# A change to a kernel

A Trainium2 kernel in Tile for eight cores. Each change is traced through the code before it is run; then its result is given, and at the end why.

## The inputs

From the reference program:

~~~python
D_MODEL = 1024
BATCH = 1
SEQ = 2048
DEPTH = 1
CTX_LEN = 256
GRID_W = 64
HG_HEADS = 8
HG_HEAD_DIM = 128
HG_WIDTH = HG_HEADS * HG_HEAD_DIM
CONV_GROUPS = 8
CONV_WIDTH = 1024
CONV_K = 3
MIX_WIDTH = HG_WIDTH + CONV_WIDTH
HG_COLS = 5 * HG_WIDTH
CONV_COLS = 4 * CONV_WIDTH
IN_COLS = HG_COLS + CONV_COLS
CHUNK = 64
EPS = 1e-6
kernel_name = 'hymba_hgrn2_shortconv_prefix_dit'
_drawn_inputs = setup_float32
def setup_float32(seed: int = 0) -> dict:
    key = jax.random.key(0)
    ks = jax.random.split(key, 13)
    f32 = jnp.float32
    x = jax.random.normal(ks[0], (BATCH, SEQ, D_MODEL), f32)
    c = jax.random.normal(ks[1], (BATCH, D_MODEL), f32)
    ctx = jax.random.normal(ks[2], (BATCH, CTX_LEN, D_MODEL), f32)
    c_ctx = jax.random.normal(ks[3], (D_MODEL,), f32)
    norm_w = 1.0 + 0.02 * jax.random.normal(ks[4], (DEPTH, D_MODEL), f32)
    w_ada = 0.5 * D_MODEL ** -0.5 * jax.random.normal(ks[5], (DEPTH, D_MODEL, 3 * D_MODEL), f32)
    b_ada = 0.02 * jax.random.normal(ks[6], (DEPTH, 3 * D_MODEL), f32)
    w_in = D_MODEL ** -0.5 * jax.random.normal(ks[7], (DEPTH, D_MODEL, IN_COLS), f32)
    hg_lb_logits = 0.1 * jax.random.normal(ks[8], (2, DEPTH + 1, HG_WIDTH), f32)
    hg_onorm_w = 1.0 + 0.02 * jax.random.normal(ks[9], (DEPTH, HG_HEAD_DIM), f32)
    conv_w = CONV_K ** -0.5 * jax.random.normal(ks[10], (DEPTH, CONV_K, CONV_WIDTH), f32)
    w_out = MIX_WIDTH ** -0.5 * jax.random.normal(ks[11], (DEPTH, MIX_WIDTH, D_MODEL), f32)
    final_norm_w = 1.0 + 0.02 * jax.random.normal(ks[12], (D_MODEL,), f32)
    return {'x': x, 'c': c, 'ctx': ctx, 'c_ctx': c_ctx, 'norm_w': norm_w, 'w_ada': w_ada,
            'b_ada': b_ada, 'w_in': w_in, 'hg_lb_logits': hg_lb_logits, 'hg_onorm_w': hg_onorm_w,
            'conv_w': conv_w, 'w_out': w_out, 'final_norm_w': final_norm_w}
def setup_float32(seed=0):
    import zlib
    import numpy as np
    out = dict(_drawn_inputs(seed))
    spreads = {}
    factors = {'ctx': 64.0,
     'c_ctx': 64.0,
     'norm_w': 6.53,
     'b_ada': 2.905,
     'hg_lb_logits': 33.684,
     'hg_onorm_w': 64.0,
     'final_norm_w': 8.357}
    for name, (base, spread) in spreads.items():
        noise = np.random.default_rng([zlib.crc32(name.encode()), seed]).standard_normal(out[name].shape)
        drawn = base * np.exp(spread * noise) if base else spread * noise
        out[name] = __import__('jax').numpy.asarray(drawn.astype(out[name].dtype))
    for name, factor in factors.items():
        out[name] = (out[name] * factor).astype(out[name].dtype)
    return out
def setup_inputs():
    return {k: jnp.asarray(v).astype(jnp.bfloat16) for k, v in setup_float32(0).items()}
~~~

## The kernel

This version passes the check below. Lines that stand in the diff are not repeated here, as marked.

~~~python
from concourse import mybir
import concourse.bass as bass
from concourse.masks import make_identity
from concourse.libnrt import (
    PhysicalAddress,
    get_dma_mask_from_physical,
    logical_to_physical_core_id,
)
BF = mybir.dt.bfloat16
F32 = mybir.dt.float32
I32 = mybir.dt.int32
U16 = mybir.dt.uint16
A = mybir.AluOpType
AF = mybir.ActivationFunctionType
EPS = 1e-6
MESH = ("core_a", "core_b", "hbm")
GROUPS = [list(range(8))]
def input_shard_spec():
    return {
        "w_ada": (None, None, MESH),
        "b_ada": (None, MESH),
        "hg_lb_logits": (None, None, MESH),
        "conv_w": (None, None, MESH),
    }
def kernel(tc, ins, outs):
    nc = tc.nc
    out = outs[0]
    V, G, S, PE, SY = nc.vector, nc.gpsimd, nc.scalar, nc.tensor, nc.sync
    pid = SY.partition_id()
# ... lines 30 to 67 stand in the diff
        identf = cst.tile([128, 128], F32, name="identf")
        V.tensor_copy(out=identf[:], in_=ident[:])
        ones = cst.tile([128, 128], BF, name="ones")
        V.memset(ones[:], 1.0)
        onesf = cst.tile([128, 128], F32, name="onesf")
        V.memset(onesf[:], 1.0)
        epst = cst.tile([128, 1], F32, name="epst")
        V.memset(epst[:], EPS)
        mhalf = cst.tile([128, 4], F32, name="mhalf")
        V.memset(mhalf[:], -0.5)
        ip = cst.tile([128, 32], I32, name="ip")
        it = cst.tile([128, 32], I32, name="it")
        G.iota(ip[:], pattern=[[0, 32]], base=0, channel_multiplier=1)
        G.iota(it[:], pattern=[[1, 32]], base=0, channel_multiplier=0)
        V.tensor_scalar(out=ip[:], in0=ip[:], scalar1=31, scalar2=None, op0=A.bitwise_and)
        V.tensor_tensor(out=ip[:], in0=ip[:], in1=it[:], op=A.bitwise_xor)
# ... lines 84 to 96 stand in the diff
                          rhs=sc[:, :, k], start=(k == 0), stop=(k == 7))
        ada1 = cst.tile([128, 3, 2], F32, name="ada1")
# ... lines 99 to 109 stand in the diff
        for v in range(2):
            V.scalar_tensor_tensor(out=gs[:, v, :], in0=adav[:, v, 8:16], scalar=1.0,
                                   in1=cols[:, 16:24], op0=A.add, op1=A.mult)
            V.tensor_copy(out=sh[:, v, :], in_=adav[:, v, 0:8])
        fa = cst.tile([128, 2], F32, name="fa")
        fb = cst.tile([128, 2], F32, name="fb")
        nfb = cst.tile([128, 2], F32, name="nfb")
        dl = cst.tile([128, 2], F32, name="dl")
        lg = cols[:, 24:28].rearrange("p (a b) -> p a b", b=2)
        V.tensor_tensor(out=dl[:], in0=lg[:, :, 0], in1=lg[:, :, 1], op=A.subtract)
        S.activation(out=dl[:], in_=dl[:], func=AF.Tanh, scale=0.5)
# ... lines 121 to 158 stand in the diff
        for h in range(3):
            n = NCH[h]
            T.append([cst.tile([128, 2, 128 >> l, n], F32, name=f"T{h}{l}", tag=f"T{n}_{l}", bufs=2 if l == 7 else 1) for l in range(8)])
            th.append([T[h][0][:, d] for d in range(2)])
            T16.append([cst.tile([128, 2, 128 >> l, n], BF, name=f"Tb{h}{l}", tag=f"Tb{n}_{l}") for l in range(7)])
            K.append(cst.tile([128, 2, 128, n], BF, name=f"K{h}"))
            VT.append(cst.tile([128, n, 128], BF, name=f"VT{h}"))
# ... lines 166 to 187 stand in the diff
            for d in range(2):
                V.tensor_scalar(out=T16[h][0][:, d], in0=th[h][d], scalar1=fb[:, d:d + 1],
                                scalar2=fa[:, d:d + 1], op0=A.mult, op1=A.add)
                V.tensor_scalar(out=K[h][:, d], in0=th[h][d], scalar1=nfb[:, d:d + 1],
                                scalar2=fb[:, d:d + 1], op0=A.mult, op1=A.add)
                G.tensor_scalar(out=th[h][d], in0=th[h][d], scalar1=fb[:, d:d + 1],
                                scalar2=fa[:, d:d + 1], op0=A.mult, op1=A.add)
            for l in range(7):
                src = T[h][l][:].rearrange("p d (b e) c -> p (d b) e c", e=2)
                G.tensor_tensor(out=T[h][l + 1][:].rearrange("p d b c -> p (d b) c"),
                                in0=src[:, :, 0, :], in1=src[:, :, 1, :], op=A.mult)
                if l < 6:
                    G.tensor_copy(out=T16[h][l + 1][:], in_=T[h][l + 1][:])
        def scale_blocks(h, l, arr, d, e):
            n, c = NCH[h], 1 << l
            x = arr[:, :, :, :].rearrange("p m (b e i) c -> p m b e i c", e=2, i=c)
            t = T16[h][l][:].rearrange("p d (b e) c -> p d b e c", e=2)
            dT, dA = d
            nb = 64 >> l
            a = x[:, dA, :, e]
            V.tensor_tensor(out=a, in0=a,
                            in1=t[:, dT, :, 1 - e, :].unsqueeze(2).broadcast_to([128, nb, c, n]), op=A.mult)
        def update(h, l):
            scale_blocks(h, l, K[h], (0, 0), 0)
            scale_blocks(h, l, K[h], (1, 1), 1)
            if h < 2:
                scale_blocks(h, l, Q[h], (0, 1), 1)
                scale_blocks(h, l, Q[h], (1, 0), 0)
        def interleaved(arr, l, j, ch):
            c = 1 << l
            full = arr[:]
            pstride = full.ap[0][0]
            off = full.offset + (32 * j) * 8 + ch
            return bass.AP(full.tensor, off, [[pstride, 128], [2 * c * 8, 16 // c], [128 * 8 + c * 8, 2], [8, c]])
# ... lines 222 to 228 stand in the diff
                            [[full.ap[0][0], 128], [2 * c * 8, 64 // c], [128 * 8 + c * 8, 2], [1, 8 * c]]))
            return x
        At = []
        def intra(h):
# ... lines 233 to 241 stand in the diff
                    PE.matmul(ps[b, 32 * ch:32 * ch + 32], lhsT=kd[:, b, ch], rhs=q[h][:, b, ch],
                              start=True, stop=True, tile_position=(0, 32 * j))
            S.activation(out=D[:].rearrange("p c t -> p (c t)"), in_=ps[:, 0:256], func=AF.Copy)
# ... lines 245 to 251 stand in the diff
                        PE.matmul(ps[32 * j:32 * j + 32, 32 * ch:32 * ch + 32], lhsT=x[:, 32 * j:32 * j + 32, ch],
                                  rhs=interleaved(Q[h], l, j, ch), start=True, stop=True, tile_position=(0, 32 * j))
                V.copy_predicated(out=D[:], mask=masks[:, l, :].unsqueeze(1).broadcast_to([128, 8, 32]),
                                  data=ps[:, 0:256].rearrange("p (c t) -> p c t", t=32))
                update(h, l)
# ... lines 257 to 263 stand in the diff
                    o = slice(32 * (j ^ 1), 32 * (j ^ 1) + 32)
                    PE.matmul(ps[b, 32 * ch:32 * ch + 32], lhsT=K[h][:, j & 1, b, ch], rhs=Q[h][:, (j & 1) ^ 1, o, ch],
                              start=True, stop=True, tile_position=(0, 32 * j))
            for j in range(4):
                b = slice(32 * j, 32 * j + 32)
# ... lines 269 to 275 stand in the diff
                    e = j // 2
                    o = slice(64 * (1 - e), 64 * (1 - e) + 64)
                    PE.matmul(ps[b, 64 * ch:64 * ch + 64], lhsT=K[h][:, e, b, ch], rhs=Q[h][:, 1 - e, o, ch],
                              start=True, stop=True, tile_position=(0, 32 * j))
            for e in range(2):
                b = slice(64 * e, 64 * e + 64)
                o = slice(64 * (1 - e), 64 * (1 - e) + 64)
                S.activation(out=at[b, :, o], in_=ps[b, :].rearrange("p (c t) -> p c t", t=64), func=AF.Copy)
            update(h, 6)
        KT = [cst.tile([128, 2, n, 128], BF, name=f"KT{h}", tag=f"KT{n}", bufs=1 if n == 2 else 2) for h, n in enumerate(NCH)]
# ... lines 286 to 350 stand in the diff
            a = [wk.tile([128, 8, 64], BF, name=f"cva{t}", tag=f"cva{t}", bufs=1) for t in range(3)]
            for t in range(3):
# ... lines 353 to 463 stand in the diff
~~~

## The check

Each version is built for the chip and then run in the instruction-level simulator with its race detector on. The run must end, and the outputs must be finite and agree with the reference within bounds. A version can fail by a data race, a semaphore race, a deadlock, NaN or inf, wrong values, a read of memory that it has not written, or a refusal by the build. The simulator fills memory that was never written with NaN and refuses most reads of bytes that still belong to an earlier tile. Tile gives a tile its slot at its first write; tiles of one tag take their slots in the order in which the code first writes them, while other ready work may be reordered; a deadlock over slots is found when the kernel is built. The race detector takes semaphore waits and drains, with what follows from them, as order. Queue order serves between TensorE's matmuls and transposes, except in the row-tile case below; on another engine it does not order a compute instruction's write after an earlier compute instruction's read, whatever the distance. It also counts as data races, when nothing orders them, two engines on one PSUM bank and 32-partition quadrant, reads included; two matmuls from different row tiles of one tiling mode into one bank and quadrant; and two Pool instructions in which different Q7 cores both read or both write the same 16 partitions, the cores being counted from each operand's start partition. A wait on an engine's compute instruction covers its earlier compute instructions. Most reads of SBUF or PSUM bytes last written under another tensor's name are refused, padding included.

## Change 1, to the kernel above

~~~diff
--- before.py
+++ after.py
@@ -30,38 +30,35 @@
     with (
         tc.sbuf_pool(name="cst", bufs=1) as cst,
         tc.sbuf_pool(name="wk", bufs=1) as wk,
-        tc.psum_pool(name="psum", bufs=8) as pp,
+        tc.psum_pool(name="psum", bufs=2) as pp,
     ):
-        def bank(dt=F32, n=512):
-            return pp.tile([128, n], dt, name="ps", tag="ps")
+        def bank(tag, name, dt=F32, n=512):
+            return pp.tile([128, n], dt, name=name, tag=tag)
         rows = cst.tile([35, 128], BF, name="rows")
-        def rowload(lo, n, src):
-            SY.dma_start(out=rows[lo:lo + n, :], in_=src)
-        rowload(0, 8, ins["c"][0].rearrange("(k p) -> k p", p=128))
-        rowload(8, 8, ins["c_ctx"][:].rearrange("(k p) -> k p", p=128))
-        rowload(32, 3, ins["b_ada"][0].rearrange("(k p) -> k p", p=128))
-        rowload(16, 8, ins["norm_w"][0].rearrange("(k p) -> k p", p=128))
-        rowload(24, 4, ins["hg_lb_logits"][:, :, :].rearrange("a b p -> (a b) p"))
-        rowload(28, 3, ins["conv_w"][0])
-        rowload(31, 1, ins["hg_onorm_w"][:, :])
-        wada = cst.tile([128, 8, 384], BF, name="wada", tag="ycv")
+        S.dma_start(out=rows[0:8, :], in_=ins["c"][0].rearrange("(k p) -> k p", p=128))
+        SY.dma_start(out=rows[8:16, :], in_=ins["c_ctx"][:].rearrange("(k p) -> k p", p=128))
+        wada = cst.tile([128, 8, 384], BF, name="wada", tag="ycv0")
         S.dma_start(out=wada[:], in_=ins["w_ada"][0].rearrange("(k p) c -> p k c", p=128))
-        xg = [cst.tile([128, 4, 1024], BF, name=f"xg{g}", tag="xg", bufs=4) for g in range(5)]
+        SY.dma_start(out=rows[32:35, :], in_=ins["b_ada"][0].rearrange("(k p) -> k p", p=128))
+        G.dma_start(out=rows[16:24, :], in_=ins["norm_w"][0].rearrange("(k p) -> k p", p=128))
+        G.dma_start(out=rows[24:28, :], in_=ins["hg_lb_logits"][:, :, :].rearrange("a b p -> (a b) p"))
+        G.dma_start(out=rows[28:31, :], in_=ins["conv_w"][0])
+        G.dma_start(out=rows[31:32, :], in_=ins["hg_onorm_w"][:, :])
+        xo = [cst.tile([128, 1024], BF, name=f"xo{h}") for h in range(2)]
+        xc = cst.tile([32, 1024], BF, name="xc", tag="xc")
+        for h in range(2):
+            for gg in range(2):
+                SY.dma_start(out=xo[h][64 * gg:64 * gg + 64, :],
+                             in_=ins["x"][0, bass.ds(pid * 64 + 512 * (2 * h + gg), 64), :])
+        SY.dma_start(out=xc[:], in_=ins["ctx"][0, bass.ds(pid * 32, 32), :])
         W = [cst.tile([128, 8, 128], BF, name=f"W{j}", tag=f"W{j}") for j in range(9)]
         wv = ins["w_in"][0].rearrange("(k p) (j c) -> p j k c", p=128, j=9)
-        def load_x(g):
-            for i in range(4 * g, min(4 * g + 4, 18)):
-                src = ins["x"][0, i * 128:(i + 1) * 128, :] if i < 16 else \
-                    ins["ctx"][0, (i - 16) * 128:(i - 15) * 128, :]
-                SY.dma_start(out=xg[g][:, i % 4, :], in_=src)
-        def load_w(j):
+        wo = [None] + [cst.tile([128, 4, 1024], BF, name=f"wo{q_}") for q_ in range(1, 4)]
+        def load_w(j, after=None):
+            if after is not None:
+                V.tensor_copy(out=W[j][0:1, 0, 0:1], in_=after)
             SY.dma_start(out=W[j][:], in_=wv[:, j, :, bass.ds(pid * 128, 128)])
-        load_x(0)
-        for j in (2, 3, 0, 1):
-            load_w(j)
-        for g in range(1, 5):
-            load_x(g)
-        for j in (6, 5, 7, 8, 4):
+        for j in (2, 3):
             load_w(j)
         ident = cst.tile([128, 128], BF, name="ident")
         make_identity(nc, ident[:])
@@ -84,13 +81,13 @@
         masks = cst.tile([128, 5, 32], U16, name="masks")
         for l in range(5):
             V.tensor_scalar(out=masks[:, l, :], in0=ip[:], scalar1=float(1 << l), scalar2=None, op0=A.is_ge)
-        pcol = bank(BF, 1024)
+        pcol = bank("tp", "pcol", BF, 1024)
         PE.transpose(pcol[:, 0:35], rows[:, :], ident[0:35, 0:35])
         cols = cst.tile([128, 35], F32, name="cols")
         V.tensor_copy(out=cols[:], in_=pcol[:, 0:35])
         sc = cst.tile([128, 2, 8], BF, name="sc")
         S.activation(out=sc[:].rearrange("p a k -> p (a k)"), in_=pcol[:, 0:16], func=AF.Silu)
-        pada = bank()
+        pada = bank("tp", "pada")
         for b in range(3):
             for k in range(8):
                 PE.matmul(pada[:, 2 * b:2 * b + 2], lhsT=wada[:, k, b * 128:(b + 1) * 128],
@@ -99,11 +96,12 @@
         ada = cst.tile([128, 8, 6], F32, name="ada")
         V.tensor_tensor(out=ada1[:], in0=pada[:, 0:6].rearrange("p (b v) -> p b v", b=3),
                         in1=cols[:, 32:35].unsqueeze(2).broadcast_to([128, 3, 2]), op=A.add)
-        with tc.collective(replica_groups=GROUPS, shared_outs=[ada[:]], sems=1) as cc:
-            (rs,) = cc.sems
-            inc = cc.remote_dma_broadcast_einops(
-                ada[:], ada1[:].rearrange("p b v -> p (b v)"), remote_sem=rs, repeat="R p f -> S p R f")
-            cc.wait_inc(rs, inc, acquire=[ada[:]])
+        hT = [cst.tile([128, 8, 512 if g < 4 else 256], BF, name=f"hT{g}", tag=f"hT{g}") for g in range(5)]
+        acc = tc.collective(replica_groups=GROUPS, shared_outs=[ada[:]] + [t[:] for t in hT], sems=6)
+        cc = acc.__enter__()
+        inc = cc.remote_dma_broadcast_einops(
+            ada[:], ada1[:].rearrange("p b v -> p (b v)"), remote_sem=cc.sems[5], repeat="R p f -> S p R f")
+        cc.wait_inc(cc.sems[5], inc, acquire=[ada[:]])
         adav = ada[:].rearrange("p r (b v) -> p v (r b)", v=2)
         gs = cst.tile([128, 2, 8], F32, name="gs")
         sh = cst.tile([128, 2, 8], F32, name="sh")
@@ -121,38 +119,51 @@
         V.tensor_scalar(out=fb[:], in0=dl[:], scalar1=-0.25, scalar2=0.25, op0=A.mult, op1=A.add)
         V.tensor_scalar(out=nfb[:], in0=dl[:], scalar1=0.25, scalar2=-0.25, op0=A.mult, op1=A.add)
         V.tensor_scalar(out=fa[:], in0=dl[:], scalar1=0.25, scalar2=0.75, op0=A.mult, op1=A.add)
-        hT = cst.tile([128, 8, 2304], BF, name="hT", tag="hT")
-        ssq = cst.tile([128, 20], F32, name="ssq")
-        rr = cst.tile([128, 20], F32, name="rr")
+        ssq = cst.tile([128, 3], F32, name="ssq")
+        rr = cst.tile([128, 3], F32, name="rr")
         junk = cst.tile([128, 1024], BF, name="junk")
-        def prep(g):
-            n = 4 if g < 4 else 2
-            v = 0 if g < 4 else 1
-            for i in range(4 * g, 4 * g + n):
-                S.activation(out=junk[:], in_=xg[g][:, i % 4, :], func=AF.Square, accum_out=ssq[:, i:i + 1])
-            sl = slice(4 * g, 4 * g + n)
-            G.tensor_scalar(out=rr[:, sl], in0=ssq[:, sl], scalar1=1.0 / 1024, scalar2=EPS, op0=A.mult, op1=A.add)
-            G.tensor_tensor(out=rr[:, sl], in0=rr[:, sl], in1=mhalf[:, 0:n], op=A.pow)
-            dg = wk.tile([128, 4, 128], BF, name="dg", tag="dg", bufs=2)
-            for i in range(n):
-                V.tensor_scalar(out=dg[:, i, :], in0=ident[:], scalar1=rr[:, 4 * g + i:4 * g + i + 1],
-                                scalar2=None, op0=A.mult)
+        hs = [cst.tile([128, 2, 8, 64], BF, name=f"hs{h}", tag=f"hs{h}") for h in range(2)] + [cst.tile([128, 8, 32], BF, name="hs2")]
+        def stats(h):
+            n = 128 if h < 2 else 32
+            x = (xo + [xc])[h]
+            S.activation(out=junk[0:n, :], in_=x[:], func=AF.Square, accum_out=ssq[0:n, h:h + 1])
+            sl = slice(h, h + 1)
+            G.tensor_scalar(out=rr[0:n, sl], in0=ssq[0:n, sl], scalar1=1.0 / 1024, scalar2=EPS, op0=A.mult, op1=A.add)
+            G.tensor_tensor(out=rr[0:n, sl], in0=rr[0:n, sl], in1=mhalf[0:n, 0:1], op=A.pow)
+            dg = wk.tile([128, 128], BF, name="dg", tag="dg", bufs=2)
+            V.tensor_scalar(out=dg[0:n, 0:n], in0=ident[0:n, 0:n], scalar1=rr[0:n, sl], scalar2=None, op0=A.mult)
+            pts = []
+            for b in range(2):
+                pt = bank("pj" if h == 0 else "cj" if h == 1 else "tp", f"pt{h}b{b}")
+                for k in range(4):
+                    PE.matmul(pt[:, k * n:(k + 1) * n], lhsT=x[:, (4 * b + k) * 128:(4 * b + k + 1) * 128],
+                              rhs=dg[0:n, 0:n], start=True, stop=True)
+                pts.append(pt)
+            return pts
+        def evac(h, pts):
+            n, v = (128, 0) if h < 2 else (32, 1)
             for k in range(8):
-                pt = bank()
-                for i in range(n):
-                    PE.matmul(pt[:, i * 128:(i + 1) * 128], lhsT=xg[g][:, i, k * 128:(k + 1) * 128],
-                              rhs=dg[:, i, :], start=True, stop=True)
-                o = hT[:, k, 512 * g:512 * g + 128 * n]
+                i = pts[k // 4][:, (k % 4) * n:(k % 4 + 1) * n]
+                if h < 2:
+                    i = i.rearrange("p (g t) -> p g t", g=2)
+                    o = hs[h][:, :, k, :]
+                else:
+                    o = hs[h][:, k, :]
                 if k % 2 == 0:
-                    V.tensor_scalar(out=o, in0=pt[:, 0:128 * n], scalar1=gs[:, v, k:k + 1],
+                    V.tensor_scalar(out=o, in0=i, scalar1=gs[:, v, k:k + 1],
                                     scalar2=sh[:, v, k:k + 1], op0=A.mult, op1=A.add)
                 else:
-                    S.activation(out=o, in_=pt[:, 0:128 * n], func=AF.Identity,
-                                 scale=gs[:, v, k:k + 1], bias=sh[:, v, k:k + 1])
-        def proj(j, t0, n):
-            ps = bank()
+                    S.activation(out=o, in_=i, func=AF.Identity, scale=gs[:, v, k:k + 1], bias=sh[:, v, k:k + 1])
+        def share(g):
+            src = hs[g // 2][:, g % 2] if g < 4 else hs[2][:]
+            return cc.remote_dma_broadcast_einops(hT[g][:], src, remote_sem=cc.sems[g], repeat="R p k t -> S p k (R t)")
+        def arrive(g, inc):
+            cc.wait_inc(cc.sems[g], inc, acquire=[hT[g][:]])
+        def proj(j, g, tag):
+            n = 512 if g < 4 else 256
+            ps = bank(tag, f"pj{j}g{g}")
             for k in range(8):
-                PE.matmul(ps[:, 0:n], lhsT=W[j][:, k, :], rhs=hT[:, k, t0:t0 + n], start=(k == 0), stop=(k == 7))
+                PE.matmul(ps[:, 0:n], lhsT=W[j][:, k, :], rhs=hT[g][:, k, :], start=(k == 0), stop=(k == 7))
             return ps
         NCH = (8, 8, 2)
         th, T, T16, K, Q, q, VT = [], [], [], [], [], [], []
@@ -166,22 +177,25 @@
             if h < 2:
                 Q.append(cst.tile([128, 2, 128, n], BF, name=f"Q{h}"))
                 q.append(cst.tile([128, 128, n], BF, name=f"q{h}", tag="q", bufs=2))
-        def hproj(g):
-            h, c0 = (g // 2, 4 * (g % 2)) if g < 4 else (2, 0)
-            n = 4 if g < 4 else 2
-            t0 = 512 * g
+        def place(g):
+            return (g // 2, 4 * (g % 2), 4) if g < 4 else (2, 0, 2)
+        def zproj(g):
+            h, c0, n = place(g)
             for d in range(2):
-                ps = proj(2 + d, t0, 128 * n)
+                ps = proj(2 + d, g, "pj")
                 S.activation(out=th[h][d][:, :, c0:c0 + n].rearrange("p t c -> p c t"),
                              in_=ps[:, 0:128 * n].rearrange("p (c t) -> p c t", t=128), func=AF.Tanh, scale=0.5)
-            if g < 4:
-                ps = proj(0, t0, 512)
-                S.activation(out=q[h][:, :, c0:c0 + n].rearrange("p t c -> p c t"),
-                             in_=ps[:].rearrange("p (c t) -> p c t", t=128), func=AF.Copy)
-            ps = bank()
+        def qproj(g):
+            h, c0, n = place(g)
+            ps = proj(0, g, "pj")
+            S.activation(out=q[h][:, :, c0:c0 + n].rearrange("p t c -> p c t"),
+                         in_=ps[:].rearrange("p (c t) -> p c t", t=128), func=AF.Copy)
+        def vproj(g):
+            h, c0, n = place(g)
+            ps = bank("pj", f"pj1g{g}")
             for i in range(n):
                 for k in range(8):
-                    PE.matmul(ps[:, i * 128:(i + 1) * 128], lhsT=hT[:, k, t0 + 128 * i:t0 + 128 * i + 128],
+                    PE.matmul(ps[:, i * 128:(i + 1) * 128], lhsT=hT[g][:, k, 128 * i:128 * i + 128],
                               rhs=W[1][:, k, :], start=(k == 0), stop=(k == 7))
             S.activation(out=VT[h][:, c0:c0 + n, :].rearrange("p c v -> p (c v)"), in_=ps[:, 0:128 * n], func=AF.Copy)
         def fprep(h):
@@ -222,7 +236,7 @@
         def merged(arr, l):
             c = 1 << l
             full = arr[:]
-            x = wk.tile([128, 128, 8], BF, name="X", tag="X", bufs=1)
+            x = cst.tile([128, 128, 8], BF, name="X", tag="hs0")
             V.tensor_copy(
                 out=x[:].rearrange("p (b e i) c -> p b e (i c)", e=2, i=c),
                 in_=bass.AP(full.tensor, full.offset,
@@ -233,9 +247,9 @@
             At.append(cst.tile([128, 8, 128], BF, name=f"At{h}"))
             at = At[h]
             D = wk.tile([128, 8, 32], BF, name="D", tag="D", bufs=2)
-            kd = wk.tile([128, 128, 8], BF, name="kd", tag="kd", bufs=1)
+            kd = cst.tile([128, 128, 8], BF, name="kd", tag="xc")
             V.tensor_tensor(out=kd[:], in0=K[h][:, 0], in1=K[h][:, 1], op=A.add)
-            ps = bank()
+            ps = bank("lv", f"lvd{h}")
             for ch in range(8):
                 for j in range(4):
                     b = slice(32 * j, 32 * j + 32)
@@ -245,7 +259,7 @@
             V.tensor_tensor(out=Q[h][:, 1], in0=q[h][:], in1=T16[h][0][:, 0], op=A.mult)
             V.tensor_tensor(out=Q[h][:, 0], in0=q[h][:], in1=T16[h][0][:, 1], op=A.mult)
             for l in range(5):
-                ps = bank()
+                ps = bank("lv", f"lv{l}h{h}")
                 x = merged(K[h], l)
                 for ch in range(8):
                     for j in range(4):
@@ -257,7 +271,7 @@
             for j in range(4):
                 b = slice(32 * j, 32 * j + 32)
                 V.tensor_copy(out=at[b, :, b], in_=D[b, :, :])
-            ps = bank()
+            ps = bank("lv", f"lv5h{h}")
             for ch in range(8):
                 for j in range(4):
                     b = slice(32 * j, 32 * j + 32)
@@ -269,7 +283,7 @@
                 o = slice(32 * (j ^ 1), 32 * (j ^ 1) + 32)
                 S.activation(out=at[b, :, o], in_=ps[b, 0:256].rearrange("p (c t) -> p c t", t=32), func=AF.Copy)
             update(h, 5)
-            ps = bank()
+            ps = bank("lv", f"lv6h{h}")
             for ch in range(8):
                 for j in range(4):
                     b = slice(32 * j, 32 * j + 32)
@@ -286,65 +300,75 @@
         def ktrans(h):
             n = NCH[h]
             for d in range(2):
-                ps = bank(BF, 1024)
+                ps = bank("tp", f"kt{h}{d}", BF, 1024)
                 for ch in range(n):
                     PE.transpose(ps[:, ch * 128:(ch + 1) * 128], K[h][:, d, :, ch], ident[:])
                 S.activation(out=KT[h][:, d].rearrange("p c k -> p (c k)"), in_=ps[:, 0:128 * n], func=AF.Copy)
-        St = [cst.tile([128, 16, 128], BF, name=f"St{d}") for d in range(2)]
+        St = [[cst.tile([128, 8, 128], BF, name=f"St{d}{h}") for h in range(2)] for d in range(2)]
         sctx = cst.tile([128, 2, 128], BF, name="sctx")
-        def umm(d, cidx):
-            h, ch = (2, cidx - 16) if cidx >= 16 else (cidx // 8, cidx % 8)
-            ps = bank()
-            PE.matmul(ps[:, 0:128], lhsT=KT[h][:, d, ch, :], rhs=VT[h][:, ch, :], start=True, stop=True)
-            return ps, T[h][7][:, d, 0, ch:ch + 1]
-        def states():
+        def state(d, c):
+            return St[d][c // 8][:, c % 8, :]
+        def ubank(d, chunks):
+            ps = bank(("tp", "pj")[d], f"u{d}c{chunks[0]}")
+            for i, c in enumerate(chunks):
+                h, ch = (2, c - 16) if c >= 16 else (c // 8, c % 8)
+                PE.matmul(ps[:, 128 * i:128 * i + 128], lhsT=KT[h][:, d, ch, :], rhs=VT[h][:, ch, :], start=True, stop=True)
+            return ps
+        def decay(d, c):
+            h, ch = (2, c - 16) if c >= 16 else (c // 8, c % 8)
+            return T[h][7][:, d, 0, ch:ch + 1]
+        def ctx_states():
             for d in range(2):
-                first, second = ((16, 17), (17, 16))[d]
-                ps, _ = umm(d, first)
+                order = ((16, 17), (17, 16))[d]
+                ps = ubank(d, order)
                 V.tensor_copy(out=sctx[:, d, :], in_=ps[:, 0:128])
-                ps, t = umm(d, second)
-                V.scalar_tensor_tensor(out=St[d][:, 0 if d == 0 else 15, :], in0=sctx[:, d, :], scalar=t,
-                                       in1=ps[:, 0:128], op0=A.mult, op1=A.add)
-            for s in range(15):
-                for d in range(2):
-                    c = s if d == 0 else 15 - s
+                V.scalar_tensor_tensor(out=state(d, 0 if d == 0 else 15), in0=sctx[:, d, :], scalar=decay(d, order[1]),
+                                       in1=ps[:, 128:256], op0=A.mult, op1=A.add)
+        def chain(plan):
+            banks = [ubank(d, ch) for d, ch in plan]
+            for i in range(4):
+                for (d, ch), ps in zip(plan, banks):
+                    c = ch[i]
                     nx = c + 1 if d == 0 else c - 1
-                    ps, t = umm(d, c)
-                    V.scalar_tensor_tensor(out=St[d][:, nx, :], in0=St[d][:, c, :], scalar=t,
-                                           in1=ps[:, 0:128], op0=A.mult, op1=A.add)
-        yhg = cst.tile([128, 2048], BF, name="yhg")
-        ycv = cst.tile([128, 2048], BF, name="ycv", tag="ycv")
-        sg = [cst.tile([128, 1024], BF, name=f"sg{h}", tag="q", bufs=2) for h in range(2)]
+                    if 0 <= nx <= 15:
+                        V.scalar_tensor_tensor(out=state(d, nx), in0=state(d, c), scalar=decay(d, c),
+                                               in1=ps[:, 128 * i:128 * i + 128], op0=A.mult, op1=A.add)
+        yhg = [cst.tile([128, 8, 128], BF, name=f"yhg{h}") for h in range(2)]
+        ycv = [cst.tile([128, 8, 128], BF, name=f"ycv{h}", tag=f"ycv{h}") for h in range(2)]
+        sg = [cst.tile([128, 512], BF, name=f"sg{g}", tag=f"sg{g}") for g in range(4)]
+        def slot(y, g):
+            return y[g // 2][:, :, 64 * (g % 2):64 * (g % 2) + 64]
+        def byrank(a):
+            return a.rearrange("p (r i) -> p r i", i=64)
         def outputs(g):
             h, c0 = g // 2, 4 * (g % 2)
-            po = bank()
+            po = bank("lv", f"po{g}")
             for i in range(4):
                 ch, c = c0 + i, 4 * g + i
                 o = po[:, i * 128:(i + 1) * 128]
                 PE.matmul(o, lhsT=VT[h][:, ch, :], rhs=At[h][:, ch, :], start=True, stop=False)
-                PE.matmul(o, lhsT=St[0][:, c, :], rhs=Q[h][:, 1, :, ch], start=False, stop=False)
-                PE.matmul(o, lhsT=St[1][:, c, :], rhs=Q[h][:, 0, :, ch], start=False, stop=True)
+                PE.matmul(o, lhsT=state(0, c), rhs=Q[h][:, 1, :, ch], start=False, stop=False)
+                PE.matmul(o, lhsT=state(1, c), rhs=Q[h][:, 0, :, ch], start=False, stop=True)
             sq = wk.tile([128, 512], BF, name="sq", tag="sq", bufs=1)
             S.activation(out=sq[:], in_=po[:], func=AF.Square)
-            p2 = bank()
+            p2 = bank("lv", f"pss{g}")
             PE.matmul(p2[:], lhsT=ones[:], rhs=sq[:], start=True, stop=True)
-            ln = wk.tile([128, 512], F32, name="ln", tag="ln", bufs=1)
+            ln = cst.tile([128, 512], F32, name="ln", tag="xc")
             S.activation(out=ln[:], in_=p2[:], func=AF.Ln, scale=1.0 / 128, bias=epst[:, 0:1])
             rs_ = wk.tile([128, 512], BF, name="rs_", tag="rs_", bufs=1)
             S.activation(out=rs_[:], in_=ln[:], func=AF.Exp, scale=-0.5)
             y1 = wk.tile([128, 512], BF, name="y1", tag="y1", bufs=1)
             V.scalar_tensor_tensor(out=y1[:], in0=po[:], scalar=cols[:, 31:32], in1=rs_[:], op0=A.mult, op1=A.mult)
-            V.tensor_tensor(out=yhg[:, 512 * g:512 * g + 512], in0=y1[:], in1=sg[g // 2][:, 512 * (g % 2):512 * (g % 2) + 512], op=A.mult)
+            V.tensor_tensor(out=slot(yhg, g), in0=byrank(y1[:]), in1=byrank(sg[g][:]), op=A.mult)
         up = [cst.tile([128, 8, 66], BF, name=f"up{i}") for i in range(2)]
         for u in up:
             V.memset(u[:, :, 0:1], 0.0)
             V.memset(u[:, :, 65:66], 0.0)
         def conv(g):
-            t0 = 512 * g
-            ps = proj(7, t0, 512)
+            ps = proj(7, g, "cj")
             cg = wk.tile([128, 512], BF, name="cg", tag="cg", bufs=2)
             S.activation(out=cg[:], in_=ps[:], func=AF.Copy)
-            ps = proj(5, t0, 512)
+            ps = proj(5, g, "cj")
             u = up[g % 2]
             V.tensor_tensor(out=u[:, :, 1:65], in0=ps[:].rearrange("p (r w) -> p r w", w=64),
                             in1=cg[:].rearrange("p (r w) -> p r w", w=64), op=A.mult)
@@ -353,111 +377,130 @@
                 G.tensor_scalar(out=a[t][:], in0=u[:, :, t:t + 64], scalar1=cols[:, 28 + t:29 + t], scalar2=None, op0=A.mult)
             G.tensor_tensor(out=a[0][:], in0=a[0][:], in1=a[1][:], op=A.add)
             G.tensor_tensor(out=a[0][:], in0=a[0][:], in1=a[2][:], op=A.add)
-            ps = proj(8, t0, 512)
+            ps = proj(8, g, "cj")
             sl = wk.tile([128, 512], BF, name="sl", tag="sl", bufs=2)
             S.activation(out=sl[:], in_=ps[:], func=AF.Silu)
-            ps = proj(6, t0, 512)
+            ps = proj(6, g, "cj")
             bv = wk.tile([128, 512], BF, name="bv", tag="bv", bufs=2)
             V.tensor_tensor(out=bv[:], in0=ps[:], in1=a[0][:].rearrange("p r w -> p (r w)"), op=A.mult)
-            V.tensor_tensor(out=ycv[:, t0:t0 + 512], in0=bv[:], in1=sl[:], op=A.mult)
+            V.tensor_tensor(out=slot(ycv, g), in0=byrank(bv[:]), in1=byrank(sl[:]), op=A.mult)
         def gate(g):
-            ps = proj(4, 512 * g, 512)
-            S.activation(out=sg[g // 2][:, 512 * (g % 2):512 * (g % 2) + 512], in_=ps[:], func=AF.Silu)
+            ps = proj(4, g, "cj")
+            return S.activation(out=sg[g][:], in_=ps[:], func=AF.Silu)
         yar = [[cst.tile([128, 8, 128], BF, name=f"yar{b}{h}", tag=f"W{2 * b + h}") for h in range(2)] for b in range(2)]
         def a2a(b, h):
-            src = (yhg, ycv)[b]
+            src = (yhg, ycv)[b][h]
             dst = yar[b][h]
             with tc.collective(replica_groups=GROUPS, shared_outs=[dst[:]], sems=1) as cc:
                 (r_,) = cc.sems
-                inc_ = cc.remote_dma_broadcast_einops(
-                    dst[:], src[:, 1024 * h:1024 * h + 1024].rearrange("p (s f) -> p s f", s=8),
-                    remote_sem=r_, rearrange="R p S f -> S p R f")
+                inc_ = cc.remote_dma_broadcast_einops(dst[:], src[:], remote_sem=r_, rearrange="R p S f -> S p R f")
                 cc.wait_inc(r_, inc_, acquire=[dst[:]])
-        prep(0)
-        prep(1)
-        hproj(0)
-        prep(2)
-        hproj(1)
-        prep(3)
-        fprep(0)
-        hproj(2)
-        prep(4)
-        intra(0)
-        hproj(3)
-        hproj(4)
-        fprep(2)
-        fprep(1)
-        for l in range(7):
-            update(2, l)
-        ktrans(2)
-        ktrans(0)
-        intra(1)
-        ktrans(1)
-        states()
-        wo = [cst.tile([128, 4, 1024], BF, name=f"wo{q_}", tag="xg", bufs=4) for q_ in range(4)]
-        xo = cst.tile([128, 2, 1024], BF, name="xo", tag="Tb8_0")
-        for q_ in (2, 3, 0, 1):
+        p0 = stats(0)
+        evac(0, p0)
+        i0, i1 = share(0), share(1)
+        load_w(0, hs[0][0:1, 0, 7, 0:1])
+        load_w(1, hs[0][0:1, 0, 7, 0:1])
+        p1 = stats(1)
+        evac(1, p1)
+        p2 = stats(2)
+        evac(2, p2)
+        i2, i3, i4 = share(2), share(3), share(4)
+        for j in (7, 5, 8, 6, 4):
+            load_w(j, hs[2][0:1, 7, 0:1])
+        for q_ in (2, 3, 1):
             SY.dma_start(out=wo[q_][:], in_=ins["w_out"][0, 512 * q_:512 * q_ + 512].rearrange("(k p) c -> p k c", p=128))
-        for h in range(2):
-            SY.dma_start(out=xo[:, h, :], in_=ins["x"][0, bass.ds(pid * 128 + h * 1024, 128), :])
-        for g in range(4):
-            conv(g)
-            if g % 2:
-                a2a(1, g // 2)
-        for g in range(4):
-            gate(g)
-        fg = cst.tile([128, 2, 1024], BF, name="fg", tag="KT8", bufs=2)
-        gbc, fnw = fg[:, 0, :], fg[:, 1, :]
-        SY.dma_start(out=fnw, in_=ins["final_norm_w"][:].unsqueeze(0).broadcast_to([128, 1024]))
+        for g, i in enumerate((i0, i1, i2, i3, i4)):
+            arrive(g, i)
+        acc.__exit__(None, None, None)
+        gbc = cst.tile([128, 1024], BF, name="gbc")
+        fnw = cst.tile([128, 1024], BF, name="fnw")
+        SY.dma_start(out=fnw[:], in_=ins["final_norm_w"][:].unsqueeze(0).broadcast_to([128, 1024]))
         for hh in range(2):
-            pg = bank()
+            pg = bank("tp", f"pg{hh}")
             for i in range(4):
                 dgf = wk.tile([128, 128], F32, name="dgf", tag="dgf", bufs=2)
                 V.tensor_scalar(out=dgf[:], in0=identf[:], scalar1=adav[:, 0, 16 + 4 * hh + i:17 + 4 * hh + i],
                                 scalar2=None, op0=A.mult)
                 PE.matmul(pg[:, i * 128:(i + 1) * 128], lhsT=onesf[:], rhs=dgf[:], start=True, stop=True)
             S.activation(out=gbc[:, 512 * hh:512 * hh + 512], in_=pg[:], func=AF.Copy)
-        for g in range(4):
+        for h in range(2):
+            for p in (zproj, qproj, vproj):
+                p(2 * h)
+                p(2 * h + 1)
+            fprep(h)
+            intra(h)
+            if h == 0:
+                zproj(4)
+                vproj(4)
+                fprep(2)
+                for l in range(7):
+                    update(2, l)
+                ktrans(2)
+                ctx_states()
+                ktrans(0)
+                chain([(0, (0, 1, 2, 3))])
+                chain([(0, (4, 5, 6, 7))])
+        for g in (2, 3, 0, 1):
+            last = gate(g)
+        with tc.issue_after(last.ins):
+            S.preload_act_table_set("natural_log_exp_and_others")
+        ktrans(1)
+        chain([(1, (15, 14, 13, 12)), (0, (8, 9, 10, 11))])
+        chain([(1, (11, 10, 9, 8)), (0, (12, 13, 14, 15))])
+        for g in (2, 3):
             outputs(g)
+        a2a(0, 1)
+        chain([(1, (7, 6, 5, 4))])
+        chain([(1, (3, 2, 1, 0))])
+        for g in (1, 0):
+            outputs(g)
+        a2a(0, 0)
+        wo[0] = cst.tile([128, 4, 1024], BF, name="wo0", tag="T8_0")
+        SY.dma_start(out=wo[0][:], in_=ins["w_out"][0, 0:512].rearrange("(k p) c -> p k c", p=128))
+        for q_ in (2, 3, 1, 0):
+            for k in range(4):
+                V.tensor_tensor(out=wo[q_][:, k, :], in0=wo[q_][:, k, :], in1=gbc[:], op=A.mult)
+        for g in (2, 3, 0, 1):
+            conv(g)
             if g % 2:
-                a2a(0, g // 2)
-        fint = cst.tile([128, 2, 8, 1024], BF, name="fint", tag="hT")
-        fot = cst.tile([128, 2, 1024], BF, name="fot", tag="KT8", bufs=2)
-        x1t = cst.tile([128, 2, 1024], F32, name="x1t", tag="T8_0")
-        fin = [fint[:, h] for h in range(2)]
-        fo = [fot[:, h] for h in range(2)]
-        with tc.collective(replica_groups=GROUPS, shared_outs=[fint[:]], sems=2) as fcc:
-            for h in range(2):
-                x1 = x1t[:, h]
-                pc = [bank(), bank()]
+                a2a(1, g // 2)
+        fin = [[cst.tile([128, 8, 512], BF, name=f"fin{h}{c}", tag=f"hT{2 * h + c}") for c in range(2)] for h in range(2)]
+        with tc.collective(replica_groups=GROUPS, shared_outs=[fin[h][c][:] for h in range(2) for c in range(2)], sems=4) as fcc:
+            for h in (1, 0):
+                pc = [bank("pj" if h else "tp", f"pc{h}{c}") for c in range(2)]
+                s2 = wk.tile([128, 4], F32, name="s2", tag="s2", bufs=2)
                 for b in (1, 0):
-                    for r in range(8):
-                        for c in range(2):
-                            PE.matmul(pc[c][:], lhsT=yar[b][h][:, r, :], rhs=wo[2 * b + r // 4][:, r % 4, 512 * c:512 * c + 512],
-                                      start=(b == 1 and r == 0), stop=(b == 0 and r == 7))
+                    for c in range(2):
+                        cs = slice(512 * c, 512 * c + 512)
+                        if b:
+                            PE.matmul(pc[c][:], lhsT=ident[:], rhs=xo[h][:, cs], start=True, stop=False)
+                        for r in range(8):
+                            PE.matmul(pc[c][:], lhsT=yar[b][h][:, r, :], rhs=wo[2 * b + r // 4][:, r % 4, cs],
+                                      start=False, stop=(b == 0 and r == 7))
+                for c in range(2):
+                    S.activation(out=junk[:, 512 * c:512 * c + 512], in_=pc[c][:], func=AF.Square, accum_out=s2[:, c:c + 1])
+                    if c == 0:
+                        V.tensor_scalar(out=s2[:, 2:3], in0=s2[:, 0:1], scalar1=1.0 / 1024, scalar2=EPS, op0=A.mult, op1=A.add)
+                S.activation(out=s2[:, 3:4], in_=s2[:, 1:2], func=AF.Ln, scale=1.0 / 1024, bias=s2[:, 2:3])
+                S.activation(out=s2[:, 3:4], in_=s2[:, 3:4], func=AF.Exp, scale=-0.5)
                 for c in range(2):
                     cs = slice(512 * c, 512 * c + 512)
-                    V.tensor_tensor(out=x1[:, cs], in0=pc[c][:], in1=gbc[:, cs], op=A.mult)
-                V.tensor_tensor(out=x1, in0=x1, in1=xo[:, h, :], op=A.add)
-                s2 = wk.tile([128, 2], F32, name="s2", tag="s2", bufs=2)
-                S.activation(out=junk[:], in_=x1, func=AF.Square, accum_out=s2[:, 0:1])
-                S.activation(out=s2[:, 1:2], in_=s2[:, 0:1], func=AF.Ln, scale=1.0 / 1024, bias=epst[:, 0:1])
-                S.activation(out=s2[:, 1:2], in_=s2[:, 1:2], func=AF.Exp, scale=-0.5)
-                V.scalar_tensor_tensor(out=fo[h], in0=x1, scalar=s2[:, 1:2], in1=fnw, op0=A.mult, op1=A.mult)
-                if True:
-                    r_ = fcc.sems[h]
+                    fo = cst.tile([128, 512], BF, name=f"fo{h}{c}", tag=f"sg{2 * h + c}")
+                    V.scalar_tensor_tensor(out=fo[:], in0=pc[c][:], scalar=s2[:, 3:4], in1=fnw[:, cs], op0=A.mult, op1=A.mult)
+                    r_ = fcc.sems[2 * h + c]
                     for arm in tc.SwitchCoreId([mybir.EngineType.Pool], n=128):
                         r = arm.logical % 8
                         base = arm.logical - r
                         t = logical_to_physical_core_id(base)
                         pa = PhysicalAddress.from_phys(t)
                         m = get_dma_mask_from_physical(int(arm) % 128, t)
-                        fcc.remote_dma(fin[h][:, r, :], fo[h], remote_sem=r_, pid=pa.pnc, routing_id=pa.rid,
+                        fcc.remote_dma(fin[h][c][:, r, :], fo[:], remote_sem=r_, pid=pa.pnc, routing_id=pa.rid,
                                       dma_engine_mask=m)
                         if r == 0:
                             tot = sum(bin(get_dma_mask_from_physical(logical_to_physical_core_id(base + s), t)).count("1")
                                       for s in range(8))
-                            fcc.wait_inc(r_, tot, acquire=[fin[h]])
-                with tc.If(pid == 0):
-                    for r in range(8):
-                        SY.dma_start(out=out[0, h * 1024 + r * 128:h * 1024 + (r + 1) * 128, :], in_=fin[h][:, r, :])
+                            fcc.wait_inc(r_, tot, acquire=[fin[h][c][:]])
+                    with tc.If(pid == 0):
+                        for gg in range(2):
+                            SY.dma_start(out=out[0, 512 * (2 * h + gg):512 * (2 * h + gg) + 512, cs].rearrange("(r i) c -> i r c", i=64),
+                                         in_=fin[h][c][64 * gg:64 * gg + 64, :, :])
~~~

### Trace

1. Hunks in order.
 - Pools: `psum` goes from one tag with 8 buffers to `bufs=2` under tags tp, pj, cj, lv. Row loads spread over S, SY and G. `wada` moves to tag ycv0. `xg` is replaced by `xo[0..1]` and `xc`, which hold this core's own tokens; `wo1..3` get their own bytes.
 - `load_w(j, after)` adds a one-element V write.
 - One collective `acc`, 6 semaphores, covers `ada` and `hT0..4`.
 - `prep` becomes `stats`/`evac`/`share`/`arrive`, and `proj` reads `hT[g]`. `hproj` is split in three.
 - `X` goes to tag hs0; `kd` and `ln` go to tag xc.
 - States: `ubank`, `ctx_states`, `chain`; `St` is split by half. `yhg`, `ycv`, `sg` are split; token layout is by rank.
 - Tail: `wo` is multiplied by `gbc`, x is added by an identity matmul, the norm is split in column halves, `fin` takes tags hT0..3, `fo` takes sg tags, 4 semaphores.

2. PSUM count. Each tag holds 2 KiB tiles: BF 1024 or F32 512. 4 tags x 2 buffers = 8 banks, which is all of them. Can any tag need three live tiles? tp: `pcol`, `pada`, then `pt2b0/b1` (evacuated by `evac(2)`), `pg0/1`, `kt20/21`, `u0c16`, and so on; at most two are live. pj: `pt0b0/b1`, then projections read at once by S. cj: `pt1b0/b1`, then gate and conv banks, each read before the second next. lv: `po` and `pss` together make two, and `ln` and `y1` free them. `chain` with two plans takes one tp and one pj. No slot cycle.

3. Same bank, two engines. `evac` reads one `pt` with V for even k and S for odd k, where the old code gave each k a bank. Is that a collision? Each bank is one tensor, and Tile serializes a same-bank pair of different engines within a tensor. The same covers `po`, and `pc` under S Square then V. Closed.

4. Token layout. `xo[h]` partition 64gg+i is token pid*64+512(2h+gg)+i. The matmul with `dg` gives [feature, token]; `evac` writes `hs[h][:, gg, k, i]`. `share(g)` sends [128, 8, 64] into `hT[g]` at (R t) = 64r+t, so column 64r+i of group g is token 512g+64r+i. First: g=0, r=0, i=0 gives 0. Middle: g=2, r=3 gives 1216. Last: g=3, r=7, i=63 gives 2047. Context: 8 x 32 = 256 columns, matching `hT4`. Correct.

5. Small context shapes. For h=2, n=32: `dg[0:32, 0:32]`, `rr[0:32, 2:3]` and `mhalf[0:32, 0:1]` are all written before use. `lhsT=xc[:, ...]` is [32,128], `rhs` [32,32], output 128 x 32, four blocks in 128 columns. The K=32 matmuls sit at row 0 only, and later users of the bank wait for V and S to read it. Legal.

6. `load_w(0, hs[0][0:1, 0, 7, 0:1])`: the element is written by S at k=7, V copies BF to BF in SBUF, and the SY DMA then overwrites all of `W[j]`, a tracked write after write. W loads 2,3,0,1,7,5,8,6,4: nine of nine. No unwritten read.

7. Semaphores. `ada` uses `sems[5]`, groups use `sems[0..4]`, one wait each. No count is shared. Every core broadcasts all five groups before its first `arrive`, and a share takes its data from own tokens and from `ada`, whose broadcast sends only own data. No cross-core cycle. `__exit__` follows the last `arrive`.

8. Reused bytes.
 - ycv0: `wada` is dead after `pada`; `ycv0` is written in `conv(0)`.
 - xc: `xc`, then `kd` twice, then `ln`, each fully written (2048 bytes).
 - hs0: `hs0` is the source of two remote broadcasts, then `X` overwrites it. Could V write before those sends have read? The release of a tile depends on all accessors, and the send is an accessor recorded through `cc`. How its local completion is counted is not printed. `X` also follows `intra(0)`, which depends on `arrive(0)` and `arrive(1)`, though arrivals alone do not prove every outgoing read. Some risk remains.
 - T8_0: `wo0` is 4*1024*2 = 8192 bytes, as is T (2*128*8*4); T[1][0] was last used in `fprep(1)`. T8_0 passes from h=0 to h=1 after `fprep(0)`.
 - W0..3 to `yar`: the last projections with W0..3 are in the h loop, before any `a2a`.
 - hT0..3 to `fin`: after conv. sg to `fo`: after `outputs`.

9. State chain. Context: d=0 gives St0 = U16*decay(17)+U17; d=1 gives St15 = U17*decay(16)+U16, as before. Chain d=0: 0..3 gives 1..4, 4..7 gives 5..8, then 9..12 and 13..15 (c=15 gives nx=16, skipped). Chain d=1: 15..12 gives 14..11, 11..8 gives 10..7, 7..4 gives 6..3, 3..0 gives 2..0. `outputs(2)` needs 8..11 in both directions, all written; `outputs(1)` and `outputs(0)` come after the last chains. Closed. KT[0] stays live, since KT8 has two buffers.

10. Output layout. `slot(y, g)` puts token 64r+i at [r, 64gg+i]; the all-to-all gives core r its 128 columns in the order of `xo[h]` partitions. The DMA out writes rows 512(2h+gg)+64r+i from `fin` partition 64gg+i. They agree. All four `yar` are filled, by a2a(0,1), (0,0), (1,1), (1,0).

11. Tail arithmetic. `wo` times `gbc` per output column equals gating after the product, with one more bf16 rounding per weight. The identity matmul opens each group with `start=True`; the last r at b=0 has `stop=True`. `s2[2]` = half0/1024 + EPS is the bias, and Ln takes half1/1024 plus it, which is the full mean square. V reads one PSUM operand in each op. Values hold.

12. SBUF space in bytes per partition, padded to 32.
 - rows 256, ycv0 6144, xo 4096, xc 2048, W 18432, wo1-3 24576: 55552.
 - Constants and small tiles 2848: 58400. hT 36864: 95264. junk, ssq, rr 2112: 97376. hs 4608: 101984.
 - T 16384+4128: 122496. T16 8128+2048: 132672. K 9216, VT 4608: 146496. Q, q 12288: 158784. At 4096: 162880. KT 9216: 172096.
 - St, sctx 8704: 180800. yhg, ycv1 6144: 186944. sg 4096: 191040. up 2112: 193152. gbc, fnw 4096: 197248.
 - wk: dg 512, D 1024, sq/rs_/y1 3072, cg 2048, cva 3072, sl 2048, bv 2048, dgf 1024, s2 64 = 14912: 212160.

 The Trainium skill's SBUF page gives about 208 KiB usable after the 16 KiB scratch. It fits with about 700 bytes left. A hidden allocation of 1 KiB would break it, but none is printed.

13. Remaining. `S.preload_act_table_set` behind `last.ins` only changes which table set is loaded; conv's later Silu gets its own load from the compiler pass that the Trainium skill's ScalarE page describes. `fcc` waits on four separate semaphores, one per `fin`, each acquired in the r == 0 arm before the pid 0 store.

14. Weighing. No certain fault was found. The riskiest new access is `X` over the bytes of `hs0`, closed by the tile release that depends on all accessors; next is the space margin of about 700 bytes. The forecast is a pass, with a build refusal over space or a race on `hs0` as the residual possibilities.

Verdict before the run: it passes the check (chance of passing: 75 in 100).

### Result

The version passed the check.

## Why change 1 passed

A near version read memory that it had not written, or went out of bounds:

~~~text
concourse.bass_interp.WorkerFailure: Worker process crashed during simulation: 1 (exit code 1), 2 (exit code 1), 3 (exit code 1), 4 (exit code 1), 5 (exit code 1), 6 (exit code 1), 7 (exit code 1), 8 (exit code 1)
Worker 1 raised RuntimeError: Attempt to read data for sbuf tensor sg2_298 (id: 122) accessed memory that's uninitialized
(The other workers' errors are in this exception's `raised`, and on stderr.)
~~~

From that version to this one:

~~~diff
--- before.py
+++ after.py
@@ -441,4 +441,8 @@
                 chain([(0, (0, 1, 2, 3))])
                 chain([(0, (4, 5, 6, 7))])
+        for g in (2, 3, 0, 1):
+            last = gate(g)
+        with tc.issue_after(last.ins):
+            S.preload_act_table_set("natural_log_exp_and_others")
         ktrans(1)
         chain([(1, (15, 14, 13, 12)), (0, (8, 9, 10, 11))])
@@ -452,8 +456,4 @@
             outputs(g)
         a2a(0, 0)
-        for g in (2, 3, 0, 1):
-            last = gate(g)
-        with tc.issue_after(last.ins):
-            S.preload_act_table_set("natural_log_exp_and_others")
         wo[0] = cst.tile([128, 4, 1024], BF, name="wo0", tag="T8_0")
         SY.dma_start(out=wo[0][:], in_=ins["w_out"][0, 0:512].rearrange("(k p) c -> p k c", p=128))
~~~

The place where the order could most easily have broken is `sg`. In `outputs(g)` the line `V.tensor_tensor(out=slot(yhg, g), in0=byrank(y1[:]), in1=byrank(sg[g][:]), op=A.mult)` reads a tile whose only earlier writer is `gate(g)`, through `return S.activation(out=sg[g][:], in_=ps[:], func=AF.Silu)`. The passing version runs `for g in (2, 3, 0, 1): last = gate(g)` before `ktrans(1)` and so before every `outputs` call. All four `sg` tiles, each [128, 512], are written in full by then.

The near version ran the same loop after `a2a(0, 0)`, behind all four `outputs` calls. The first of those is `outputs(2)`, which reads `sg[2]`; the message names `sg2_298` as uninitialized, which fits exactly. The later write could not serve as its source, because Tile derives dependencies from the order in which the code writes and reads a tile. The two printed hunks move only that loop and the table preload tied to it, so nothing else explains the difference.

The deciding rule comes from the code's program order and from the message: a tile must be written before its first read. How a chip would treat the near version is not run.

The trace in hindsight. One step is false in its wording: step 8 says that `X` "also follows `intra(0)`", but `intra(0)` itself writes it, through `merged`; its dependence on the two arrivals holds through `K[0]`. The recount gives 212160 bytes, about 700 under the usable space. The step that mattered for this result is missing, though: step 9 checked the states that `outputs(2)` needs, "8..11 in both directions", but not `sg[2]`, and step 8 treats `sg` only as later bytes for `fo`. The result settles, in the simulator, the doubt in step 8 about `hs0` being rewritten by `X`, and the space margin of step 12. Step 8 rested on how `cc` counts its sends, which is not printed; the run reported no race there.

To carry over. When a change reorders phases around a per-group tile such as `sg`, list for each consumer call every tile it reads and confirm that the producing call stands earlier in the code.
